# A change to a kernel

A Trainium2 kernel in raw Bass. Each change is traced through the code before it is run; then its result is given, and at the end why.

## The inputs

From the reference program:

~~~python
D_MODEL = 1024
BATCH = 1
SEQ = 512
DEPTH = 2
CHUNK = 64
N_A = DEPTH // 2
N_B = DEPTH - N_A
CONV_WIDTH = 3
N_HEADS = 16
HEAD_DIM = D_MODEL // N_HEADS
D_FF = -(-8 * D_MODEL // (3 * 256)) * 256
Q_BLOCK = 128
N_MOD = 6
LN_EPS = 1e-5
DEEPNORM_ALPHA = (2.0 * DEPTH) ** 0.25
DEEPNORM_BETA = (8.0 * DEPTH) ** -0.25
DEPTH_2 = 1
MLA_HEADS = 4
QK_NOPE = 128
QK_ROPE = 64
V_HEAD = 128
Q_LORA = 256
KV_LORA = 256
QK_HEAD = QK_NOPE + QK_ROPE
MLA_WIDTH = MLA_HEADS * V_HEAD
HG_HEADS = 4
HG_DK = 128
HG_DV = 128
HG_FDIM = HG_HEADS * HG_DK
HG_WIDTH = HG_HEADS * HG_DV
D_MIX = MLA_WIDTH + HG_WIDTH
D_FF_2 = -(-8 * D_MODEL // (3 * 256)) * 256
PLE_DIM = 256
ROPE_THETA = 10000.0
EPS = 1e-6
IN_SIZES = (Q_LORA, KV_LORA, QK_ROPE, HG_FDIM, HG_FDIM, HG_FDIM, HG_WIDTH, HG_WIDTH)
D_IN = sum(IN_SIZES)
IN_SPLITS = tuple(int(v) for v in np.cumsum(IN_SIZES)[:-1])
_drawn_inputs = setup_inputs
def setup_inputs(seed=0):
    out = dict(first_inputs(seed))
    for name, value in second_inputs(seed + 1).items():
        if name != "x":
            out[name + "_2"] = value
    return out
def setup_inputs(seed=0):
    import zlib
    import numpy as np
    out = dict(_drawn_inputs(seed))
    spreads = {}
    factors = {'b_ada': 3.555,
     'b_ada_kv': 8.0,
     'w_k': 3.313,
     'w_f': 8.0,
     'b_f': 4.729,
     'attn_w_q': 3.316,
     'g_qa_2': 8.0,
     'g_kva_2': 8.0,
     'g_qn_2': 8.0,
     'g_kn_2': 8.0,
     'lb_param_2': 64.0,
     'g_ple_2': 200.0,
     'g_hgo_2': 8.0,
     'g_ffn_2': 7.414,
     'p_2': 3.195,
     'w_ple_gate_2': 4.554,
     'w_ple_proj_2': 3.2}
    for name, (base, spread) in spreads.items():
        noise = np.random.default_rng([zlib.crc32(name.encode()), seed]).standard_normal(out[name].shape)
        drawn = base * np.exp(spread * noise) if base else spread * noise
        out[name] = __import__('jax').numpy.asarray(drawn.astype(out[name].dtype))
    for name, factor in factors.items():
        out[name] = (out[name] * factor).astype(out[name].dtype)
    return out
~~~

## The kernel

This version passes the check below. Parts that the changes do not touch are left out, as marked.

~~~python
from contextlib import ExitStack
from itertools import zip_longest
import numpy as np
import concourse.bass as bass
from concourse import mybir
F32 = mybir.dt.float32
F32R = mybir.dt.float32r
I32 = mybir.dt.int32
ALU = mybir.AluOpType
ACT = mybir.ActivationFunctionType
P = 128
S = 512
D = 1024
DT = D // P
# ... lines 15 to 28 left out
FIRST_STEPS = 8
C_IDENT, C_ONES, C_MEAN, C_MASK, C_TRIF, C_TRIB, C_ROT, C_RESET, C_FREQ, C_HALF = 0, 128, 256, 384, 512, 576, 640, 768, 1280, 1281
C_COLS = 1283
PAIR_COLS = 4 * P
def constant_table():
# ... lines 34 to 36 left out
    t[:, C_MEAN:C_MEAN + P] = 1 / D
# ... lines 38 to 51 left out
    half, pair = P // 2, np.zeros((P, PAIR_COLS), np.float32)
    for n in range(2):
        rows = slice(n * half, (n + 1) * half)
# ... lines 55 to 59 left out
    def __init__(self, sem, by=1):
        self.sem, self.by, self.n = sem, by, 0
class Marks:
    def __init__(self):
        self.signals, self.table, self.counting = [], {}, True
    def counter(self, sem, by=1):
        self.signals.append(Signal(sem, by))
        return self.signals[-1]
    def mark(self, signal, *event):
        signal.n += signal.by
        if self.counting:
            self.table[event] = (signal, signal.n)
        return signal.sem, signal.by
# ... lines 73 to 76 left out
    def due(self, seen, *events):
        if self.counting:
            return []
        need = {}
        for event in events:
            if event is not None:
                s, n = self.table[event]
                if n > max(seen.get(s, 0), need.get(s, 0)):
                    need[s] = n
        seen.update(need)
        return [(s.sem, n) for s, n in need.items()]
# ... lines 88 to 94 left out
    return home[:, start * S:start * S + n * width].rearrange("p (n w) -> p n w", n=n)
def wide(ap):
    return ap.unsqueeze(2).to_broadcast((P, NCH, CHUNK))
def chunks(ap):
    return ap.rearrange("p (n c) -> p n c", n=NCH)
def program(nc, t, out):
    with ExitStack() as ctx:
        marks = Marks()
        mark, due = marks.mark, marks.due
        signal = lambda name, by=1: marks.counter(ctx.enter_context(nc.semaphore(name)), by)
        small_landed, c_landed, x_landed = (signal(n, 16) for n in ("small_landed", "c_landed", "x_landed"))
        pos_landed, p_landed, wf_landed = (signal(n, 16) for n in ("pos_landed", "p_landed", "wf_landed"))
        pair_landed, forget_stored = signal("pair_landed", 16), signal("forget_stored", 16)
        spill_stored, spill_loaded, keys_stored = (signal(n, 16) for n in ("spill_stored", "spill_loaded", "keys_stored"))
        keys_landed = [signal(f"keys_landed{i}", 16) for i in range(2)]
        forget_landed = [signal(f"forget_landed{i}", 16) for i in range(2)]
        out_stored = signal("out_stored", 16)
        w_landed = [signal(f"w_landed{i}", 16) for i in range(3)]
        mod_landed = [signal(f"mod_landed{i}", 16) for i in range(2)]
        first_landed = [signal(f"first_landed{i}", 16) for i in range(FIRST_STEPS)]
        bank_full, turned_full, sums_full = signal("bank_full"), signal("turned_full"), signal("sums_full")
        scores_full, values_full = signal("scores_full"), signal("values_full")
        hi_cut, act_moved, act_curve = signal("hi_cut"), signal("act_moved"), signal("act_curve")
        act_operand, act_state = signal("act_operand"), signal("act_state")
        lo_cut, dve_bank, dve_stream = signal("lo_cut"), signal("dve_bank"), signal("dve_stream")
        dve_small, dve_operand, dve_mods = signal("dve_small"), signal("dve_operand"), signal("dve_mods")
        dve_state, dve_probs = signal("dve_state"), signal("dve_probs")
        pool_operand, pool_stream, pool_state = signal("pool_operand"), signal("pool_stream"), signal("pool_state")
# ... lines 123 to 137 left out
        X = tiles(x_home, DT)
        oh, off = at("operand_hi", DT * S, F32R)
        ol = at("operand_lo", DT * S, F32R)[0]
        H_hi, H_lo = tiles(oh, DT), tiles(ol, DT)
# ... lines 142 to 156 left out
        vecs = at("vectors", 256, F32)[0]
        mods = at("modulations", 14 * DT, F32)[0]
# ... lines 159 to 164 left out
        B = [ctx.enter_context(nc.psum_tensor(f"bank{i}", [P, S], F32)) for i in range(8)]
        ident, ones, mean_w = (cst[:, c:c + P] for c in (C_IDENT, C_ONES, C_MEAN))
# ... lines 167 to 191 left out
        def vcol(name, i=0, n=1, rows=P):
            c = COLUMN[name] + i
            return vecs[0:rows, c:c + n]
        SEGS = [("w_ada", 0, i) for i in range(6)] + [("w_ada", 1, 0), ("w_ada", 1, 1), ("w_ada_kv", 0, 0),
                ("w_ada_kv", 0, 1)] + [("w_ada", 1, i) for i in (2, 3, 4, 5)]
        STEPS = 4 * len(SEGS)
        first_slot = m_raw + [v for v in (a_home[:, 0:4 * S], a_home[:, 4 * S:8 * S], a_home[:, 8 * S:12 * S],
                                          a_home[:, 12 * S:16 * S], g_home[:, 8 * S:12 * S], g_home[:, 12 * S:16 * S])]
        mod_slot = lambda g: first_slot[g] if g < FIRST_STEPS else m_raw[g % 2]
        def mod_of(*seg):
            n = SEGS.index(seg)
            return mods[:, n * DT:(n + 1) * DT], ("mods", n)
# ... lines 204 to 222 left out
        for j in range(DT // 2):
            for part, name in ((1, "conv_c"), (2, "conv_v"), (0, "conv_b")):
                put_full(name, t["conv_w_in"][0], [part * D + j * COL])
        put_full("conv_out", t["conv_w_out"][0], span(0, D))
        put_ffn("ffn0", t["ffn_w_gate"][0], t["ffn_w_up"][0], t["ffn_w_down"][0])
        put_full("fox_q", t["attn_w_q"][0], span(0, D))
        for c0 in span(0, D):
            put_full("fox_k", t["w_k"], [c0])
            put_full("fox_v", t["w_v"], [c0])
        put_full("fox_o", t["attn_w_o"][0], span(0, D))
# ... lines 233 to 256 left out
        put_full("mix_o", t["w_o_2"][0], span(0, D))
        put_ffn("ffn2", t["w_gate_2"][0], t["w_up_2"][0], t["w_down_2"][0])
        put_plain("ple_proj", t["w_ple_proj_2"][0], 0, 2, 0, 1024)
        put_full("ple_gate", t["w_ple_gate_2"][0], span(0, D))
# ... lines 261 to 292 left out
        mod_c = cols[:, 30 * DT:31 * DT]
        RR, R = slice(0, ROPE), slice(0, FOX_HEADS)
        cw = lambda j, d: vcol("conv_w", j * DT + d)
        xn = view(g_home, 0, TT, D)
# ... lines 297 to 307 left out
        v_nat = [g_home[:, n * S:n * S + D] for n in (8, 10, 20, 22)]
# ... lines 309 to 368 left out
        rk_of = lambda h: X[6 + h % 2]
# ... lines 370 to 383 left out
        class Scan:
# ... lines 385 to 394 left out
            def before(self, h):
# ... lines 396 to 400 left out
        forward = Scan(0, X[0:6], B[6], B[7], 0)
        backward = [Scan(1, home, B[6 * (1 - h % 2)], B[6 * (1 - h % 2) + 1], 1 + h % 3)
                    for h, home in enumerate((X[0:6], A[0:6], A[6:12], X[0:6]))]
# ... lines 404 to 445 left out
        o_nat = view(g_home, 4, TT, D)
        def sync_program(e):
# ... lines 448 to 458 left out
            def load_mod(g):
                if g >= STEPS or g < loaded["mod"]:
                    return
                loaded["mod"] += 1
                name, layer, i = SEGS[g // 4]
                q = g % 4
                src = t[name][layer] if name == "w_ada" else t[name]
                src = src.rearrange("(p k) n -> p k n", k=DT)[:, 2 * q:2 * q + 2, i * GS:(i + 1) * GS]
                if g >= FIRST_STEPS:
                    for s in due(seen, ("mod_used", g - 2 if g >= FIRST_STEPS + 2 else g - FIRST_STEPS)):
                        e.wait_ge(*s)
                e.dma_start(mod_slot(g).rearrange("p (k n) -> p k n", k=2), src).then_inc(
                    *mark(first_landed[g] if g < FIRST_STEPS else mod_landed[g % 2], "mod", g))
            def load_forget(p):
                for s in due(seen, ("forget_stored",), ("fox_max", p - 2, 2) if p >= 2 else ("mods", len(SEGS) - 1)):
                    e.wait_ge(*s)
                for hh in range(2):
                    e.dma_start(fox_fb(p, hh), forget_sums[2 * p + hh:2 * p + hh + 1, :].to_broadcast((P, S))).then_inc(
                        *mark(forget_landed[p % 2], "forget", p))
            def load_keys(pair):
                for s in due(seen, ("keys_stored",), ("spilled",), ("mla_max", TT - 1) if pair else None):
                    e.wait_ge(*s)
# ... lines 481 to 493 stand in the diff
            for i in range(N):
                if i == where["z_cq"][0]:
                    for s in due(seen, ("rms_low", 0, DT - 1)):
                        e.wait_ge(*s)
                    e.dma_start(pos_i, t["positions_2"].to_broadcast((P, S))).then_inc(*mark(pos_landed, "pos"))
                    for s in due(seen, ("x_normed", DT - 1), ("rms_full", 0, DT - 1), ("rms_sq", 0, DT - 1)):
                        e.wait_ge(*s)
# ... lines 501 to 519 left out
                load_mod(FIRST_STEPS + i + 1)
# ... lines 521 to 529 left out
                        load_forget(p)
            for i in range(TT):
                for s in due(seen, ("o", i, 0), ("o", i, 1)):
                    e.wait_ge(*s)
                e.dma_start(out[0, i * P:(i + 1) * P, :], o_nat[:, i, :]).then_inc(*mark(out_stored, "out"))
            for s in due(seen, ("out",)):
                e.wait_ge(*s)
# ... lines 537 to 543 stand in the diff
                ins.then_inc(*mark(sums_full, "mod_sum", seg))
            def take(i):
                g = FIRST_STEPS + i
                if g % 4 == 0 and 2 <= g // 4 - 1 < len(SEGS):
                    mod_sum(g // 4 - 1)
            def product(i, hi, lo, hi_of, lo_of, start=True, stop=True, order=None, before=()):
                _, kt, n, _ = plan[i]
                wh, wl, pos = w_tile(i, False), w_tile(i, True), place_of[i]
                order = list(order or range(kt))
                for k in order:
                    for b in range(n // P):
                        bank, c = bank_at(pos + b)[:, :], slice(b * P, (b + 1) * P)
                        first, last = start and k == order[0], k == order[-1]
                        for s in due(seen, ("hi", i), hi_of(k), emptied(pos + b) if first else None,
                                     *(before if first else ())):
                            e.wait_ge(*s)
                        e.matmul(bank, wh[:, k, c], hi[k], start=first, stop=False)
                        for s in due(seen, ("lo", i)):
                            e.wait_ge(*s)
                        e.matmul(bank, wl[:, k, c], hi[k], start=False, stop=False)
                        for s in due(seen, lo_of(k)):
                            e.wait_ge(*s)
                        ins = e.matmul(bank, wh[:, k, c], lo[k], start=False, stop=stop and last)
                        if last and stop:
                            ins.then_inc(*mark(bank_full, "full", pos + b))
                        elif last and b == n // P - 1:
                            ins.then_inc(*mark(bank_full, "half", i))
                if stop:
                    marks.table[("used", i)] = marks.table[("full", pos + n // P - 1)]
                else:
                    marks.table[("used", i)] = marks.table[("half", i)]
            def product_tokens(i, hi_of, lo_of):
                wh, wl, pos = w_tile(i, False), w_tile(i, True), place_of[i]
                for ti in range(TT):
                    bank, c = bank_at(pos + ti)[:, 0:COL], slice(ti * P, (ti + 1) * P)
                    for s in due(seen, ("hi", i), ("lo", i), emptied(pos + ti)):
                        e.wait_ge(*s)
                    for k in range(DT):
                        for s in due(seen, hi_of(k), lo_of(k)):
                            e.wait_ge(*s)
                        e.matmul(bank, H_hi[k][:, c], wh[:, k, :], start=k == 0, stop=False)
                        e.matmul(bank, H_hi[k][:, c], wl[:, k, :], start=False, stop=False)
                        ins = e.matmul(bank, H_lo[k][:, c], wh[:, k, :], start=False, stop=k == DT - 1)
# ... lines 587 to 602 left out
            def ln_sums(n):
                parts = ((x_total, x_squares, ("total", n, 5), ("sq_added", n, 5)),
                         (X[6], sq_ring[1], ("shifted", n, 6), ("sq", n, 6)), (X[7], sq_ring[0], ("shifted", n, 7), ("sq", n, 7)))
                for i, (x, x2, x_ready, x2_ready) in enumerate(parts):
                    last = i == 2
                    for s in due(seen, x_ready, (("vecs",), ("centred", 0, DT - 1), ("fox_o_lo", FOX_PAIRS - 1), ("centred", 2, DT - 1))[n]):
# ... lines 609 to 618 left out
            def residual(name, parts, hi, lo, hi_of, lo_of, n_ln=None, order=None):
                for c, i in enumerate(where[name]):
# ... lines 621 to 624 left out
                    product(i, hi[k0:], lo[k0:], lambda k: hi_of(k0 + k), lambda k: lo_of(k0 + k), h == 0, h == parts - 1, order)
                    if c == 2 * parts - 1 and n_ln is not None:
                        ln_mean(n_ln)
            def ffn(name, n_ln, hi_of, lo_of):
                for part in range(2):
                    for j, g, u in ffn_chunks(name, part)[0]:
                        take(g)
                        product(g, H_hi, H_lo, hi_of, lo_of)
                        take(u)
                        product(u, H_hi, H_lo, hi_of, lo_of)
                    residual(f"{name}_down{part}", 2, G_hi, G_lo, lambda f: ("ghi", name, FFN_PARTS[part][0] + f),
                             lambda f: ("glo", name, FFN_PARTS[part][0] + f), n_ln if part == 1 else None)
            for s in due(seen, ("small",), ("cleared",)):
                e.wait_ge(*s)
# ... lines 639 to 651 stand in the diff
                for name in ("conv_c", "conv_v", "conv_b"):
                    i = where[name][j]
                    take(i)
                    product(i, H_hi, H_lo, h0, l0_, before=[("x_moved", DT - 1)])
            residual("conv_out", 1, G_hi, G_lo, lambda f: ("ghi", "conv", f), lambda f: ("glo", "conv", f), 0)
            ln_sums(0)
            ffn("ffn0", 1, lambda k: ("h", "ln", 0, k), lambda k: ("hlo", "ln", 0, k))
            ln_sums(1)
            for i in where["fox_q"]:
                take(i)
                product(i, H_hi, H_lo, lambda k: ("h", "ln", 1, k), lambda k: ("hlo", "ln", 1, k))
            h_kv, l_kv = (lambda k: ("h", "kv", k)), (lambda k: ("hlo", "kv", k))
            for k in range(DT):
                wh, wl = (w[:, k * P:(k + 1) * P] for w in (fgate_hi, fgate_lo))
                for s in due(seen, ("fgate",), h_kv(k), ("centred", 1, DT - 1)):
                    e.wait_ge(*s)
                e.matmul(B[6][:, :], wh, H_hi[k], start=k == 0, stop=False)
                e.matmul(B[6][:, :], wl, H_hi[k], start=False, stop=False)
                for s in due(seen, l_kv(k)):
                    e.wait_ge(*s)
                ins = e.matmul(B[6][:, :], wh, H_lo[k], start=False, stop=k == DT - 1)
            ins.then_inc(*mark(sums_full, "forget_in"))
            take(where["fox_k"][0])
            product(where["fox_k"][0], H_hi, H_lo, h_kv, l_kv)
# ... lines 676 to 678 left out
            def fox_scores(p, x):
                start = 0
                for i in FOX_TILES[x]:
                    n = (i + 1) * P
                    for hh in range(2):
                        r = slice(FOX_DIM * hh, FOX_DIM * hh + FOX_DIM)
# ... lines 685 to 690 left out
                for i in FOX_TILES[x]:
                    n = (i + 1) * P
                    for half in range(2):
                        for hh in range(2):
                            r = slice(FOX_DIM * hh, FOX_DIM * hh + FOX_DIM)
# ... lines 696 to 701 left out
            def fox_turn(p, x):
                last = (p, x - 1) if x else (p - 1, 2)
                before = [("fox_pt", *last, hh) for hh in range(2)] if p or x else [("normed", 1, DT - 1)]
                for hh in range(2):
                    bank, c = (turn_bank[0], 2 * P * hh) if x == 2 else (turn_bank[hh], 0)
                    for i in FOX_TILES[x]:
                        for j in range(i + 1):
                            for s in due(seen, ("prob", p, hh, i), *before):
                                e.wait_ge(*s)
                            ins = e.transpose(bank[:, c:c + P], fox_probs(hh, i)[:, j * P:(j + 1) * P], ident)
                            c += P
                    ins.then_inc(*mark(turned_full, "fox_turned", p, x, hh))
            def fox_values(p):
                for j in range(TT):
                    for hh in range(2):
                        r, h = slice(FOX_DIM * hh, FOX_DIM * hh + FOX_DIM), 2 * p + hh
# ... lines 718 to 723 left out
            def fox_unit(i, b, ks):
                name, pos = plan[i][0], place_of[i] + b
                wh, wl = w_tile(i, False), w_tile(i, True)
                for k in ks:
# ... lines 728 to 730 left out
                    if name == "fox_v":
                        bank, c = bank_at(pos)[:, 0:COL], slice(b * P, (b + 1) * P)
                        for s in due(seen, ("lo", i)):
                            e.wait_ge(*s)
                        e.matmul(bank, H_hi[k][:, c], wh[:, k, :], start=first, stop=False)
                        e.matmul(bank, H_hi[k][:, c], wl[:, k, :], start=False, stop=False)
                        ins = e.matmul(bank, H_lo[k][:, c], wh[:, k, :], start=False, stop=last)
                    else:
                        bank, c = bank_at(pos)[:, :], slice(b * P, (b + 1) * P)
                        hi, lo = (O_hi, O_lo) if name == "fox_o" else (H_hi, H_lo)
# ... lines 741 to 760 left out
            for i in where["fox_o"][2:]:
                product(i, O_hi, O_lo, lambda k: ("fox_o_hi", k), lambda k: ("fox_o_lo", k))
# ... lines 763 to 777 left out
            def z_product(name, j=0):
                i = where[name][j]
                take(i)
                product(i, H_hi, H_lo, hz, lz)
            def turn_by(x, bank, event, *before):
                for s in due(seen, *before):
# ... lines 784 to 821 left out
            def mla_values_in(ti):
                pos, c = place_of[CKV] + TT + ti, slice(ti * P, (ti + 1) * P)
# ... lines 824 to 861 left out
            e.transpose(B[6][0:HT, P:2 * P], mla_r[:, HT:2 * HT], ident).then_inc(*mark(turned_full, "keys_turned"))
            z_product("z_ff", 0)
            bank_left = lambda n: ("emptied", max(pos for pos in range(place_of[mla_first]) if bank_line[pos] == n))
            def mla_scores(u):
                q = slice(u % TT * P, (u % TT + 1) * P)
# ... lines 867 to 870 left out
                for hh, h in enumerate(heads_of(u)):
                    r = slice(ROPE * hh, ROPE * hh + ROPE)
# ... lines 873 to 904 left out
            def mix_unit(c, b, k):
                i = where["mix_o"][c]
                bank, cc = bank_at(place_of[i] + b)[:, :], slice(b * P, (b + 1) * P)
# ... lines 908 to 915 left out
            def rec_pairs(sc, h):
                w = sc.way
                for n in range(NCH):
                    r, c = slice(CHUNK * (n % 2), CHUNK * (n % 2) + CHUNK), slice(n * CHUNK, (n + 1) * CHUNK)
                    o = slice(n // 2 * CHUNK, n // 2 * CHUNK + CHUNK)
# ... lines 921 to 926 left out
                for i in range(TT):
                    ins = e.transpose(sc.odd[:, i * P:(i + 1) * P], sc.el[:, i * P:(i + 1) * P], ident)
                ins.then_inc(*mark(turned_full, "rec_turned", w, h))
            def rec_old(sc, h):
                if sc.fwd:
                    return [("fwd_moved", h - 1), ("rec_chain", 0, h - 1)] if h else [("keys_moved",), ("mods", len(SEGS) - 1)]
# ... lines 933 to 937 left out
            def rec_states(sc, h):
                w = sc.way
                for n in range(NCH):
                    r = slice(CHUNK * (n % 2), CHUNK * (n % 2) + CHUNK)
# ... lines 942 to 945 left out
            def rec_output(sc, h):
                w = sc.way
                for i in range(TT):
                    c = slice(i * P, (i + 1) * P)
# ... lines 950 to 952 left out
                    before = [n for n in (2 * i, 2 * i + 1) if n != sc.order[0]]
                    for n in before:
                        c = slice(n * CHUNK, (n + 1) * CHUNK)
                        ins = e.matmul(sc.even[:, c], sc.state(h, n), sc.bs[:, c], start=False, stop=n == before[-1], skip_group_check=True)
# ... lines 957 to 989 left out
            for c, i in enumerate(where["mix_o"]):
                product(i, mix_hi, mix_lo, mix_event(("mla_hi", "rhi")), mix_event(("mla_lo", "rlo")), c >= 2, True,
# ... lines 992 to 1002 left out
            for k in range(2):
                for i in range(TT):
                    for s in due(seen, ("p",), ("emptied", place_of[where["mix_o"][-1]] + 1)):
                        e.wait_ge(*s)
                    ins = e.transpose(B[6 + k][:, i * P:(i + 1) * P], view(e_home, 0, TT, 2 * P)[:, i, k * P:(k + 1) * P], ident)
# ... lines 1008 to 1011 left out
            for d in range(DT):
                if d == DT // 2:
                    rms_spread(2)
                pos, c = place_of[i] + d, slice(d * P, (d + 1) * P)
# ... lines 1016 to 1025 left out
            for i in where["ple_gate"]:
                take(i)
                product(i, H_hi, H_lo, lambda k: ("h", "rms", 2, k), lambda k: ("rms_low", 2, k))
            for i in range(TT):
                for half in range(2):
                    n = 2 * i + half
                    for m in range(4):
# ... lines 1033 to 1035 left out
                        ins = e.transpose(B[n % 4][:, m * P:(m + 1) * P], X[d][:, i * P:(i + 1) * P], ident)
                    ins.then_inc(*mark(turned_full, "o_turned", i, half))
        def scalar_program(e):
            seen = {}
            cuts = [0]
            def cut(i):
                if i >= N or i < cuts[0]:
                    return
                cuts[0] += 1
                n = plan[i][1] * plan[i][2]
                for s in due(seen, ("w", i), ("used", i - 2) if i >= 2 else None, ("lo", i - 2) if i >= 2 else None):
                    e.wait_ge(*s)
                e.activation(w_hi[i % 2][:, 0:n], w_raw[i % 3][:, 0:n], ACT.Copy).then_inc(*mark(hi_cut, "hi", i))
            def take(i):
                cut(i)
                cut(i + 1)
            def empty(pos, dst, func, event, *before, scale=1.0):
                for s in due(seen, ("full", pos), *before):
                    e.wait_ge(*s)
                e.activation(dst, bank_at(pos)[:, :], func, scale=scale).then_inc(*mark(act_moved, *event))
                marks.table[("emptied", pos)] = marks.table[event]
            def split(dst, src, event, *before):
                for s in due(seen, *before):
                    e.wait_ge(*s)
                e.activation(dst, src, ACT.Copy).then_inc(*mark(act_operand, *event))
            def operand_hi(event, d, a, b, *before):
                for s in due(seen, *before):
                    e.wait_ge(*s)
                e.activation(H_hi[d], X[d], ACT.Identity, scale=a[:, d:d + 1], bias=b[:, d:d + 1]).then_inc(
                    *mark(act_operand, *event, d))
            def square(dst, src, event, *before):
                for s in due(seen, *before):
# ... lines 1068 to 1071 left out
            def ln_gather(n, d):
                if d == 2:
# ... lines 1074 to 1076 left out
                    e.activation(x_shift, B[4][:, :], ACT.Copy, scale=D / (2 * P)).then_inc(*mark(act_moved, "shift", n))
                for i in range(0 if d == 2 else d, d + 1) if d >= 2 else ():
                    dst = x_squares if i == 0 else sq_ring[(i - 1) % 2]
                    square(dst, X[i], ("sq", n, i), ("shifted", n, i), sq_free(n, i))
# ... lines 1081 to 1084 left out
            def residual(name, parts, n_ln=None, rms=None):
                for c, i in enumerate(where[name]):
                    take(i)
                    if c % parts == parts - 1:
                        for d in (2 * (c // parts), 2 * (c // parts) + 1):
                            if n_ln is not None:
                                ln_gather(n_ln, d)
                            if rms is not None:
                                square(x_squares if d == 0 else sq_ring[(d - 1) % 2], X[d], ("sq", "rms", rms, d), ("x_added", name, d),
# ... lines 1094 to 1107 left out
                                  hidden_free(name, part, f))
                    residual(f"{name}_down{part}", 2, n_ln if part == 1 else None, rms if part == 1 else None)
            for s in due(seen, ("c",)):
                e.wait_ge(*s)
            e.activation(c_act[:, :], c_act[:, :], ACT.Silu).then_inc(*mark(act_curve, "c_act"))
            e.dma_start(cst[:, :], t["constants"][:, 0:C_COLS]).then_inc(*mark(small_landed, "small"))
            for s in due(seen, ("cleared",)):
# ... lines 1115 to 1128 stand in the diff
                for b in range(2):
                    empty(place_of[i] + b, gate_ring[(2 * j + b) % 4], ACT.Copy, ("conv_gate", 2 * j + b),
                          ("conv_u", 2 * j + b - 4) if j >= 2 else ("hlo", "conv", DT - 1))
                take(where["conv_v"][j])
                take(where["conv_b"][j])
                for b in range(2):
                    d = 2 * j + b
                    split(G_hi[d], conv_ring[d % 2], ("ghi", "conv", d), ("conv_y", d))
            residual("conv_out", 1, 0)
            def ln_operand(n, sets=True):
                ln_root(n)
                if sets:
                    for d in range(DT):
                        operand_hi(("h", "ln", n), d, col_at(n, 0), col_at(n, 1), ("normed", n, d), ("ln_cols", n))
# ... lines 1143 to 1148 left out
            for s in due(seen, ("mods", len(SEGS) - 1)):
                e.wait_ge(*s)
            e.dma_start(pair_raw[:, 0:PAIR_COLS], t["constants"][:, C_COLS:C_COLS + PAIR_COLS]).then_inc(*mark(pair_landed, "pair_raw"))
            for j, i in enumerate(where["fox_q"]):
                if j == 2:
                    for s in due(seen, ("wf",), ("ln_sums", 1)):
                        e.wait_ge(*s)
                    e.activation(fgate_hi[:, :], wf_flat, ACT.Copy).then_inc(*mark(act_operand, "fgate_hi"))
                take(i)
                for b in range(2):
                    empty(place_of[i] + b, Q[2 * j + b], ACT.Copy, ("q_moved", 2 * j + b), scale=FOX_DIM ** -0.5)
            for d in range(DT):
                operand_hi(("h", "kv"), d, col_at(1, 2), col_at(1, 3), ("used", where["fox_q"][-1]), ("kv_cols",))
# ... lines 1162 to 1173 left out
            e.activation(pair_r[:, :], pair_raw[:, 0:PAIR_COLS], ACT.Copy).then_inc(*mark(act_operand, "pair_masks"))
            def fox_key(j, b):
                empty(place_of[where["fox_k"][j]] + b, K[2 * j + b], ACT.Copy, ("k_moved", 2 * j + b))
            def fox_value_in(j, ti):
# ... lines 1178 to 1180 left out
                e.activation(v_nat[ti][:, j * COL:(j + 1) * COL], bank_at(pos)[:, 0:COL], ACT.Copy).then_inc(*mark(act_moved, "emptied", pos))
# ... lines 1182 to 1196 left out
            def fox_move(p, x):
                for s in due(seen, ("fox_turned", p, x, 1 if x == 2 else 0), ("fox_value", p - 1) if p else ("f_scan",)):
                    e.wait_ge(*s)
                if x == 2:
                    dst = e_home[:, 12 * S:20 * S].rearrange("p (h j q) -> p h j q", h=2, j=TT)[:, :, 0:2, P:2 * P]
                    ins = e.activation(dst, turn_bank[0][:, :].rearrange("p (h j q) -> p h j q", h=2, j=2), ACT.Copy)
                else:
                    c = 0
                    for i in FOX_TILES[x]:
                        ins = e.activation(probt_view(0)[:, 0:i + 1, i * P:(i + 1) * P],
                                           turn_bank[0][:, c:c + (i + 1) * P].rearrange("p (j q) -> p j q", j=i + 1), ACT.Copy)
                        c += (i + 1) * P
                ins.then_inc(*mark(act_moved, "fox_pt", p, x, 0))
            for step in FOX:
# ... lines 1211 to 1227 left out
                elif step[0] == "values":
# ... lines 1229 to 1231 left out
                    e.activation(O_hi[p], value_bank(p)[:, :], ACT.Copy).then_inc(*mark(act_operand, "fox_o_hi", p))
# ... lines 1233 to 1236 left out
            for d in range(DT):
                square(rms_wide[d % 4], X[d], ("rms_sq", 0, d), ("x_normed", d), ("rms_sums", 0, d - 4) if d >= 4 else ("ln_sums", 3))
# ... lines 1239 to 1242 left out
            def rms_operand(n):
                for d in range(DT):
                    split(H_hi[d], full_ring[d % 3], ("h", "rms", n, d), ("rms_full", n, d))
            rms_root(0, "rms_root")
            rms_operand(0)
            def keep(name, j, bufs, func, event, *before):
                i = where[name][j]
                take(i)
                for b in range(2):
                    empty(place_of[i] + b, bufs[2 * j + b], func, (event, 2 * j + b), *before)
            keep("z_cq", 0, lat[0:2], ACT.Copy, "lat", ("mods", len(SEGS) - 1))
# ... lines 1254 to 1274 left out
            for b in range(2):
                empty(place_of[i] + b, lat[2 + b], ACT.Copy, ("lat", 2 + b))
# ... lines 1277 to 1284 left out
            empty(place_of[i], kr, ACT.Copy, ("kr",))
            latent_root(1)
            latent_split(0)
            def value_in(j):
                i = where["z_v"][j]
                take(i)
                for ti in range(TT):
# ... lines 1292 to 1294 left out
                    e.activation(v2[:, ti, j * COL:(j + 1) * COL], bank_at(pos)[:, 0:COL], ACT.Copy).then_inc(
                        *mark(act_moved, "emptied", pos))
# ... lines 1297 to 1310 left out
            for ti in range(TT):
                empty(place_of[CKV] + TT + ti, v_mla[ti], ACT.Copy, ("v_mla", ti))
# ... lines 1313 to 1325 left out
            def rec_logs(sc, h):
                w, old = sc.way, sc.before(h)
# ... lines 1328 to 1330 left out
            def rec_exps(sc, h):
                w, old = sc.way, sc.before(h)
# ... lines 1333 to 1349 left out
            def z_out(i, b):
# ... lines 1351 to 1353 left out
                if b == 0:
                    empty(place_of[i], dst[n], ACT.Copy, ("z_moved", i))
                else:
# ... lines 1357 to 1359 left out
                    e.activation(dst[n], dst[n], func).then_inc(*mark(act_moved, event, n))
# ... lines 1361 to 1369 left out
            for step in MIXER:
# ... lines 1371 to 1380 left out
                elif step[0] == "turn" and step[2] == 0:
# ... lines 1382 to 1384 left out
                    e.activation(mla_pt(0), B[4][:, :], ACT.Copy).then_inc(*mark(act_moved, "mla_pt", u, 0))
                elif step[0] == "out":
# ... lines 1387 to 1389 left out
                    e.activation(pair_cols(gh, u), B[5][:, 0:2 * P].rearrange("p (h n) -> p h n", h=2), ACT.Copy).then_inc(
                        *mark(act_operand, "mla_hi", u))
                elif step[0] == "rec":
# ... lines 1393 to 1398 left out
                    elif stage == "mask":
                        for s in due(seen, ("rec_turned", way, h), ("rec_el", way, h)):
                            e.wait_ge(*s)
                        e.activation(sc.kk, sc.odd[:, :], ACT.Copy).then_inc(*mark(act_state, "rec_kt", way, h))
                    elif stage == "added" and sc.fwd:
                        for s in due(seen, ("rec_out", 0, h)):
                            e.wait_ge(*s)
                        e.activation(ff[h], sc.even[:, :], ACT.Copy).then_inc(*mark(act_moved, "fwd_moved", h))
# ... lines 1407 to 1416 left out
            for k in range(2):
                for s in due(seen, ("p_turned", k), ("rms_sums", 2)):
                    e.wait_ge(*s)
                e.activation(full_ring[k], B[6 + k][:, :], ACT.Copy).then_inc(*mark(act_moved, "p_moved", k))
# ... lines 1421 to 1424 left out
            for d in range(DT):
                empty(place_of[i] + d, E[2 + d], ACT.Copy, ("proj", d))
# ... lines 1427 to 1433 left out
            for i in range(TT):
                for s in due(seen, ("o_turned", i, 1), ("used", where["ffn2_down1"][-1])):
                    e.wait_ge(*s)
                e.activation(o_nat[:, i, S:2 * S], B[(2 * i + 1) % 4][:, :], ACT.Copy).then_inc(*mark(act_moved, "o", i, 1))
        def vector_program(e):
            seen = {}
            cuts = [0]
            def cut(i):
                if i >= N or i < cuts[0]:
                    return
                cuts[0] += 1
                n = plan[i][1] * plan[i][2]
                for s in due(seen, ("w", i), ("hi", i), ("used", i - 2) if i >= 2 else None):
                    e.wait_ge(*s)
                e.tensor_tensor(w_lo[i % 2][:, 0:n], w_raw[i % 3][:, 0:n], w_hi[i % 2][:, 0:n].bitcast(F32), ALU.subtract).then_inc(
                    *mark(lo_cut, "lo", i))
            def mod_add(seg):
                name, layer, i = SEGS[seg]
                c = COLUMN["b_ada"] + (layer * 6 + i) * DT if name == "w_ada" else COLUMN["b_ada_kv"] + i * DT
                for s in due(seen, ("mod_sum", seg), ("vecs",)):
                    e.wait_ge(*s)
                e.tensor_tensor(mods[:, seg * DT:(seg + 1) * DT], B[7][:, 0:DT], vecs[:, c:c + DT], ALU.add).then_inc(
                    *mark(dve_mods, "mods", seg))
            def mod_step(g):
                if g < STEPS:
                    acc, q = m_acc[g // 4 % 2], g % 4
                    for kk in range(2):
                        w, ck = mod_slot(g)[:, kk * GS:(kk + 1) * GS], c_act[:, 2 * q + kk:2 * q + kk + 1]
                        if q == 0 and kk == 0:
                            for s in due(seen, ("mod", g), ("c_act",), ("mod_sum", g // 4 - 2) if g >= 8 else None):
                                e.wait_ge(*s)
                            e.tensor_scalar(acc[:, :], w, ck, None, ALU.mult).then_inc(*mark(dve_mods, "mod_half", g))
                        else:
                            for s in due(seen, ("mod", g), ("mod_half", g) if kk else ("mod_used", g - 1)):
# ... lines 1468 to 1474 stand in the diff
                cut(i + 1)
                mod_step(FIRST_STEPS + i)
            def small(dst, event, emit_ready, a, s1, op0, s2=None, op1=None):
                for s in due(seen, *emit_ready):
                    e.wait_ge(*s)
                if op1 is None:
                    e.tensor_scalar(dst, a, s1, None, op0).then_inc(*mark(dve_small, *event))
# ... lines 1482 to 1487 left out
            def modulation(n, c, g, b, scale, shift, event):
                (sc, sc_event), (sh, sh_event) = mod_of(*scale), mod_of(*shift)
                small(col_at(n, c), (event, "one"), [sc_event, ("vecs",)], sc, 1.0, ALU.add)
                pair(col_at(n, c + 1), (event, "b"), [(event, "one")], col_at(n, c), b, ALU.mult)
                pair(col_at(n, c), (event, "g"), [(event, "b")], col_at(n, c), g, ALU.mult)
                pair(col_at(n, c + 1), (event,), [(event, "g"), sh_event], col_at(n, c + 1), sh, ALU.add)
            def ln_columns(n):
# ... lines 1495 to 1500 left out
                small(col_at(n, 4), ("stream_g", n), [], g, ALPHA, ALU.mult)
                small(col_at(n, 5), ("stream_cols", n), [], b, ALPHA, ALU.mult)
            def operand_lo(event, d, tag):
                for s in due(seen, ("h", *tag, d), ("operand", *tag, d)):
                    e.wait_ge(*s)
                e.tensor_tensor(H_lo[d], full_ring[d % 3], H_hi[d].bitcast(F32), ALU.subtract).then_inc(*mark(dve_operand, *event, d))
            def diagonals(dst, r, event, *ready):
                for s in due(seen, *ready):
                    e.wait_ge(*s)
                for i in range(TT):
                    ins = e.tensor_scalar(dst[:, i * P:(i + 1) * P], ident, r[:, i:i + 1], None, ALU.mult)
                ins.then_inc(*mark(dve_small, *event))
            def newton(r, v, w, event, ready):
                pair(w, (event, "a", *ready[1:]), [ready], r, r, ALU.mult)
                pair(w, (event, "b", *ready[1:]), [(event, "a", *ready[1:])], w, v, ALU.mult)
                small(w, (event, "c", *ready[1:]), [(event, "b", *ready[1:])], w, -0.5, ALU.mult, 1.5, ALU.add)
                pair(r, (event, *ready[1:]), [(event, "c", *ready[1:])], r, w, ALU.mult)
            def ln_gather(n, d):
                name = LN_STREAM[n][0]
                if d == 1:
                    for s in due(seen, ("x_added", name, 0), ("x_added", name, 1)):
                        e.wait_ge(*s)
                    e.tensor_tensor(x_total, X[0], X[1], ALU.add).then_inc(*mark(dve_stream, "ln_pair", n))
                for i in range(0 if d == 2 else d, d + 1) if d >= 2 else ():
                    for s in due(seen, ("shift", n), ("x_added", name, i), ("ln_pair", n)):
                        e.wait_ge(*s)
                    e.tensor_tensor(X[i], X[i], x_shift, ALU.subtract).then_inc(*mark(dve_stream, "shifted", n, i))
            def normalise(n):
                v, r, w, mu = (stat[:, 4 * i:4 * i + TT] for i in range(4))
                small(mu, ("ln_mu", n), [("ln_sums", n), ("diag", "ln", n - 1) if n else None], B[5][:, 0:TT], 1.0 / D, ALU.mult)
                small(v, ("ln_stat", n), [], B[5][:, TT:2 * TT], 1.0 / D, ALU.mult, LN_EPS, ALU.add)
                pair(w, ("ln_mu2", n), [("ln_mu", n)], mu, mu, ALU.mult)
                pair(v, ("ln_var0", n), [("ln_mu2", n)], v, w, ALU.subtract)
                small(v, ("ln_var", n), [("ln_var0", n)], v, LN_EPS, ALU.max)
                def centre(d):
                    for s in due(seen, ("ln_sums", n), ("shifted", n, d)):
                        e.wait_ge(*s)
                    e.tensor_tensor(X[d], X[d], B[6][:, :], ALU.subtract).then_inc(*mark(dve_stream, "centred", n, d))
# ... lines 1539 to 1545 left out
                for d in range(DT):
                    for s in due(seen, ("spread", "ln", n), ("centred", n, d)):
                        e.wait_ge(*s)
                    e.tensor_tensor(X[d], X[d], B[4][:, :], ALU.mult).then_inc(*mark(dve_stream, "normed", n, d))
# ... lines 1550 to 1555 left out
            def residual(name, parts, gate=None, gate_event=None, n_ln=None, x_ready=None):
                for c, i in enumerate(where[name]):
                    take(i)
                    if c % parts == parts - 1:
                        for b in range(2):
# ... lines 1561 to 1563 left out
                            if gate is None:
                                ins = e.tensor_tensor(X[d], bank_at(pos)[:, :], X[d], ALU.add)
                            else:
                                ins = e.scalar_tensor_tensor(out=X[d], in0=bank_at(pos)[:, :], scalar=gate[:, d:d + 1], in1=X[d],
# ... lines 1568 to 1572 left out
            def ffn(name, seg=None, n_ln=None, x_ready=None):
                count = 0
                for part in range(2):
# ... lines 1576 to 1583 left out
                            e.tensor_tensor(prod_ring[count % 4], bank_at(pos)[:, :], gate_ring[count % 4], ALU.mult).then_inc(
                                *mark(dve_bank, "prod", name, count))
                            marks.table[("emptied", pos)] = marks.table[("prod", name, count)]
                            count += 1
                    gate, gate_event = mod_of(*seg) if seg else (None, None)
                    down = f"{name}_down{part}"
                    residual(down, 2, gate, gate_event, n_ln if part else None,
# ... lines 1591 to 1603 stand in the diff
            for d in range(DT):
                operand_lo(("hlo", "conv"), d, ("conv",))
            for j in range(DT // 2):
                take(where["conv_c"][j])
                i = where["conv_v"][j]
                take(i)
                for b in range(2):
                    d, pos = 2 * j + b, place_of[i] + b
                    u, c = u_ring[d % 2], conv_ring[d % 2]
                    for s in due(seen, ("full", pos), ("conv_gate", d), ("ghi", "conv", d - 2) if j else None,
                                 ("glo", "conv", d - 2) if j else None, ("conv_2", d - 2) if j else None):
# ... lines 1615 to 1732 left out
            def rms_root(n):
                v, r = stat[:, 0:TT], stat[:, TT:2 * TT]
                small(v, ("rms_var", n), [("rms_sums", n), ("diag", "ln", 3)], B[5][:, 0:TT], 1.0 / D, ALU.mult, RMS_EPS, ALU.add)
# ... lines 1736 to 1739 left out
            def rms_operand(n, gain, x_ready):
                for d in range(DT + 1):
                    if d < DT:
# ... lines 1743 to 1745 left out
                        e.scalar_tensor_tensor(out=full_ring[d % 3], in0=X[d], scalar=gain[:, d:d + 1], in1=B[4][:, :], op0=ALU.mult,
                                               op1=ALU.mult).then_inc(*mark(dve_stream, "rms_full", n, d))
                    if d % 2 == 0 and d > 0:
                        for s in due(seen, ("h", "rms", n, d - 1), ("rms_full", n, d - 1)):
                            e.wait_ge(*s)
                        e.tensor_tensor(H_lo[d - 1], full_ring[(d - 1) % 3], H_hi[d - 1].bitcast(F32), ALU.subtract).then_inc(
# ... lines 1752 to 1785 left out
            pair(lmax, ("l_max",), [("vecs",)], l0, l1, ALU.max)
# ... lines 1787 to 1793 left out
            small(oml, ("lower",), [("l_low",)], low, -1.0, ALU.mult, 1.0, ALU.add)
            def latent_root(half):
                v, r = stat[:, 0:TT], stat[:, TT:2 * TT]
                small(v, ("lat_var", half), [("lat_sums", half)], B[5][:, 0:TT], 1.0 / (2 * P), ALU.mult, RMS_EPS, ALU.add)
# ... lines 1798 to 1808 left out
            def rotated(x, bank, event, turned, before=None):
                for s in due(seen, turned, ("sin",), before):
# ... lines 1811 to 1999 left out
            for j, i in enumerate(where["ple_gate"]):
                take(i)
                for b in range(2):
# ... lines 2003 to 2008 left out
                    e.tensor_tensor(X[d], X[d], gate_ring[d % 4], ALU.add).then_inc(*mark(dve_stream, "x_last", d))
# ... lines 2010 to 2013 left out
        def gpsimd_program(e):
            seen = {}
            def operand(tag, d, a, b, *ready):
                for s in due(seen, ("hlo", *tag, d - 3) if d >= 3 else None, *ready):
                    e.wait_ge(*s)
                e.tensor_scalar(full_ring[d % 3], X[d], a[:, d:d + 1], b[:, d:d + 1], ALU.mult, ALU.add).then_inc(
                    *mark(pool_operand, "operand", *tag, d))
            def affine(n):
                for d in range(DT):
# ... lines 2023 to 2025 left out
                    e.tensor_scalar(X[d], X[d], col_at(n, 4)[:, d:d + 1], col_at(n, 5)[:, d:d + 1], ALU.mult, ALU.add).then_inc(
# ... lines 2027 to 2056 left out
            sh, sh_event = mod_of("w_ada", 0, 0)
            for d in range(DT):
                operand(("conv",), d, mod_c, sh, ("mod_c",), sh_event, ("x_moved", d))
            for d in range(DT):
                for s in due(seen, ("h", "conv", d), ("operand", "conv", d)):
                    e.wait_ge(*s)
                e.tensor_scalar(X[d], X[d], ALPHA, None, ALU.mult).then_inc(*mark(pool_stream, "x_alpha", d))
# ... lines 2064 to 2092 left out
            for d in range(DT):
                for s in due(seen, ("normed", 3, d)):
                    e.wait_ge(*s)
                e.tensor_scalar(X[d], X[d], g[:, d:d + 1], b[:, d:d + 1], ALU.mult, ALU.add).then_inc(*mark(pool_stream, "x_normed", d))
# ... lines 2097 to 2179 left out
~~~

## The check

Each version is built for the chip and then run in the instruction-level simulator with its race detector on. The run must end, and the outputs must be finite and agree with the reference within bounds. A version can fail by a data race, a semaphore race, a deadlock, NaN or inf, wrong values, a read of memory that it has not written, or a refusal by the build. The simulator fills memory that was never written with NaN and refuses most reads of bytes that still belong to an earlier tile. The race detector takes semaphore waits and drains, with what follows from them, as order. Queue order serves between TensorE's matmuls and transposes, except in the row-tile case below; on another engine it does not order a compute instruction's write after an earlier compute instruction's read, whatever the distance. It also counts as data races, when nothing orders them, two engines on one PSUM bank and 32-partition quadrant, reads included; two matmuls from different row tiles of one tiling mode into one bank and quadrant; and two Pool instructions in which different Q7 cores both read or both write the same 16 partitions, the cores being counted from each operand's start partition. A wait on an engine's compute instruction covers its earlier compute instructions. Most reads of SBUF or PSUM bytes last written under another tensor's name are refused, padding included.

## Change 1, to the kernel above

~~~diff
--- before.py
+++ after.py
@@ -481,13 +481,11 @@
                 for h in (2 * pair, 2 * pair + 1):
                     e.dma_start(rk_of(h), key_scales[h:h + 1, :].to_broadcast((P, S))).then_inc(*mark(keys_landed[pair], "rk", pair))
             e.dma_start(c_act[:, :], t["c"].rearrange("a (p k) -> (a p) k", k=DT)).then_inc(*mark(c_landed, "c"))
-            for g in range(3):
+            for g in range(FIRST_STEPS):
                 load_mod(g)
-            e.dma_start(xn, t["x"].rearrange("a (i p) d -> p (a i) d", p=P)).then_inc(*mark(x_landed, "x"))
-            for s in due(seen, ("small",)):
-                e.wait_ge(*s)
-            for g in range(3, FIRST_STEPS):
-                load_mod(g)
+            for half in range(2):
+                c = slice(half * D // 2, (half + 1) * D // 2)
+                e.dma_start(xn[:, :, c], t["x"].rearrange("a (i p) d -> p (a i) d", p=P)[:, :, c]).then_inc(*mark(x_landed, "x", half))
             for i in range(3):
                 load_w(i)
             load_mod(FIRST_STEPS)
@@ -537,7 +535,7 @@
         def tensor_program(e):
             seen = {}
             def mod_sum(seg):
-                for s in due(seen, ("mod_used", 4 * seg + 3), ("mods", seg - 1) if seg else ("vecs",), ("small",)):
+                for s in due(seen, ("mod_used", 4 * seg + 3), ("mods", seg - 1) if seg else None, ("small",)):
                     e.wait_ge(*s)
                 for j in range(DT):
                     ins = e.matmul(B[7][:, j:j + 1], m_acc[seg % 2][:, j * P:(j + 1) * P], ones_col, start=True, stop=True)
@@ -639,13 +637,13 @@
             for table in range(2):
                 ins = e.transpose(B[6][:, table * P:(table + 1) * P], rowbuf[table][:, 0:P], ident)
             ins.then_inc(*mark(turned_full, "vecs_turned"))
+            mod_sum(0)
             for d in range(DT):
-                for s in due(seen, ("x",), ("x_moved", d - 4) if d >= 4 else None):
+                for s in due(seen, ("x", d // (DT // 2)), ("x_moved", d - 4) if d >= 4 else None):
                     e.wait_ge(*s)
                 for i in range(TT):
                     ins = e.transpose(B[d % 4][:, i * P:(i + 1) * P], xn[:, i, d * P:(d + 1) * P], ident)
                 ins.then_inc(*mark(turned_full, "x_turned", d))
-            mod_sum(0)
             mod_sum(1)
             h0, l0_ = (lambda k: ("h", "conv", k)), (lambda k: ("hlo", "conv", k))
             for j in range(DT // 2):
@@ -1115,14 +1113,16 @@
                 e.wait_ge(*s)
             for dst, src in SMALL:
                 e.dma_start(dst, src).then_inc(*mark(small_landed, "small"))
-            for d in range(DT):
-                for s in due(seen, ("x_turned", d)):
-                    e.wait_ge(*s)
-                e.activation(X[d], B[d % 4][:, :], ACT.Copy).then_inc(*mark(act_moved, "x_moved", d))
-            cut(0)
             sh, sh_event = mod_of("w_ada", 0, 0)
-            for d in range(DT):
-                operand_hi(("h", "conv"), d, mod_c, sh, ("mod_c",), sh_event, ("x_moved", d))
+            for d in range(DT + 3):
+                if d < DT:
+                    for s in due(seen, ("x_turned", d)):
+                        e.wait_ge(*s)
+                    e.activation(X[d], B[d % 4][:, :], ACT.Copy).then_inc(*mark(act_moved, "x_moved", d))
+                if d == DT - 2:
+                    cut(0)
+                if d >= 3:
+                    operand_hi(("h", "conv"), d - 3, mod_c, sh, ("mod_c",), sh_event, ("x_moved", d - 3))
             for j in range(DT // 2):
                 i = where["conv_c"][j]
                 take(i)
@@ -1468,7 +1468,7 @@
                                 e.wait_ge(*s)
                             e.scalar_tensor_tensor(out=acc[:, :], in0=w, scalar=ck, in1=acc[:, :], op0=ALU.mult, op1=ALU.add).then_inc(
                                 *mark(dve_mods, "mod_used" if kk else "mod_half", g))
-                if g % 4 == 0 and (g == 4 or 12 <= g <= STEPS):
+                if g % 4 == 0 and 12 <= g <= STEPS:
                     mod_add(g // 4 - 1)
             def take(i):
                 cut(i)
@@ -1591,13 +1591,13 @@
                              (lambda d: ("x_added", f"{name}_down0", d)) if part else x_ready)
             for b in rowbuf:
                 e.memset(b[:, 0:P], 0.0).then_inc(*mark(dve_small, "cleared"))
-            for g in range(4):
+            for g in range(FIRST_STEPS - 1):
                 mod_step(g)
             for s in due(seen, ("vecs_turned",)):
                 e.wait_ge(*s)
             e.tensor_copy(vecs[:, :], B[6][:, 0:2 * P]).then_inc(*mark(dve_small, "vecs"))
-            for g in range(4, FIRST_STEPS):
-                mod_step(g)
+            mod_add(0)
+            mod_step(FIRST_STEPS - 1)
             mod_add(1)
             small(mod_c, ("mod_c",), [("mods", 1)], mod_of("w_ada", 0, 1)[0], 1.0, ALU.add)
             cut(0)
~~~

### Trace

1. The hunks in order.
 - Sync, start: eight `load_mod` calls run back to back and the wait on `("small",)` goes. The load of `xn` becomes two DMAs of 512 columns per token tile, both counted on `x_landed`, as events `("x", 0)` and `("x", 1)`.
 - Tensor, `mod_sum`: the seg 0 wait on `("vecs",)` goes. Bank B[7].
 - Tensor, start: `mod_sum(0)` moves ahead of the x transposes, and transpose d waits on `("x", d // 4)`. Banks B[0..3] and B[7].
 - Scalar, start: the copies into X[d] and the `operand_hi` calls are interleaved at distance 3, and `cut(0)` sits at d == 6.
 - Vector, `mod_step`: the g == 4 `mod_add(0)` goes.
 - Vector, start: `mod_step` 0..6, the `vecs` copy, `mod_add(0)`, `mod_step(7)`, `mod_add(1)`.

2. The eight early loads. `mod_slot(g)` is `first_slot[g]` for g < 8: two `m_raw` slots, four slices of `a_home` (0 to 16·S) and two of `g_home` (8·S to 16·S). Each load has its own `first_landed[g]`, so no two share a count. `xn = view(g_home, 0, TT, D)` covers 4·1024 = 4096 = 8·S columns, that is 0 to 8·S, and the last two slots start at 8·S. They meet at the edge and do not overlap. Did the dropped `small` wait protect a slot? What else lies in `a_home` at the start is left out. A slot shared with `rowbuf` would have needed a wait on `vecs_turned`, not on `small`, since the transposes read `rowbuf` after `small`; no printed line shows an overlap.

3. The order of the sync queue after that: c, mods 0..7, two x halves, three weights, then `load_mod(8)`, which waits on `("mod_used", 0)`. That mark comes from Vector's `mod_step(0)`, which needs `("mod", 0)` and `("c_act",)`, both obtainable with no later sync load. No cycle here.

4. The x halves and their counter. `x_landed` is made by `signal(n, 16)`, one semaphore. `mark(x_landed, "x", half)` does `signal.n += signal.by` and sets `self.table[event] = (signal, signal.n)`. Half 0 therefore gets 16 and half 1 gets 32. The two `e.dma_start(xn[:, :, c], ...)` calls are consecutive in the loop, and no wait stands between them.

5. The waits, by hand. For d = 0, `due(seen, ("x", 0), ...)` gives x_landed >= 16. For d = 1, 2, 3, `seen` already has 16 and nothing is emitted. For d = 4, `("x", 1)` gives x_landed >= 32, and for d = 7 nothing more is needed from x. The destination has 128 partitions, so each DMA spreads over up to 16 SDMA engines, each posting a part of the 16.

6. Can x_landed reach 16 with half 0 incomplete? Both DMAs are in flight together. The Trainium skill's page "DMA: Bandwidth & Descriptors" states that completion is not FIFO per issuing engine, and that when two DMAs in flight share a semaphore, the wait for the earlier one can pass on the later one's increments. For example, 15 increments of half 0 plus one of half 1 make 16 while eight partitions of half 0 are still missing. On each single SDMA engine the increments may well land in turn, but nothing orders the 16 engines. Does anything else delay the second DMA until the first is consumed? The only PE read of half 0 is the transpose `xn[:, i, d * P:(d + 1) * P]`, d = 0..3, and sync waits for none of it. The wait at 16 can be met by different increments. The suspicion holds.

7. Comparison with the other shared counters, to see whether this is the kernel's own pattern. `small_landed` takes many DMAs, but all carry the same event `("small",)`, so the table holds the last total and the waits ask for that total. `keys_landed[pair]` and `forget_landed[p % 2]` also have one event for a group. `mod_landed[g % 2]` has intermediate counts, yet `load_mod(g)` waits on `("mod_used", g - 2)` first, so the earlier load is finished and consumed. The wait at 32 in step 5 is a full total and is sound. Only the wait at 16 is a partial count with both DMAs outstanding.

8. `mod_sum(0)` without `vecs`. It writes B[7], while `vecs` is copied from B[6], so Vector reading B[6] beside PE writing B[7] is on different banks. `m_acc[0]` is complete by `("mod_used", 3)`. The bias is added in `mod_add(0)`, which waits on `("vecs",)` itself. `mod_sum(1)` waits on `("mods", 0)`, so Vector has read B[7] before it is rewritten. This closes.

9. Vector and PE, for a cycle. Vector runs `mod_step` 0..6, then waits on `vecs_turned`. PE emits that after `small` and `cleared`, before `mod_sum(0)`. `mod_sum(0)` then needs `mod_used` 3, already issued on Vector. `mod_add(0)` needs `mod_sum` 0. `mod_sum(1)` needs `mod_used` 7, which follows `mod_add(0)`. No cycle. The dropped g == 4 call leaves exactly one `mod_add(0)`; g = 8 gives none, g = 12 gives `mod_add(2)`, as before.

10. Scalar interleaving, for a cycle. At d = 3, X[3] is copied before `operand_hi(0)`, which waits on `mod_c`. `mod_c` needs `mods` 1, hence `mod_sum(1)`, which PE reaches after transposes 0..7. Transpose 7 waits on `("x_moved", 3)`, already issued. Distance 3 is just enough, and PE goes on. At d = 6, `cut(0)` waits on `("w", 0)`, loaded without a dependence on Scalar's later work. Vector's `cut(0)` needs `("hi", 0)` and comes after `mod_c`, so the waits run one way. At d = 8, 9, 10 the loop issues operands 5, 6, 7, the last.

11. Sharing of X[d]. Scalar's `operand_hi` reads X[d-3] after its own `x_moved` wait. Pool's `ALPHA` write waits on `("h", "conv", d)` and its own `operand`, so the write follows both reads. It closes.

12. Weighing. The riskiest remaining schedule, Scalar against PE at d = 3, closes with the `x_moved` 3 line. The fault that stands is x_landed >= 16 with two DMAs outstanding on that semaphore, met at the first x transpose. It is present in every schedule as an ambiguous wait, whatever the actual landing order. A stale read of `xn` would be its consequence, but the ambiguous wait itself is what the check names. The forecast is a semaphore race on `x_landed`.

Verdict before the run: it fails with a semaphore race (chance of passing: 7 in 100).

### Result

The version failed with a semaphore race.

~~~text
SemaphoreRace: PE (I-777) waits for semaphore $102 x_landed >= 16, which can be met by SP (I-92) (incremented it to 16) and also by SP (I-93) (incremented it to 32): on hardware the wait may pass after either.
~~~

## Trying a fix

Steps 5 and 6 of the trace found this fault. The race on $102 is PE's `x_landed >= 16`, for `("x", 0)`, while SP's I-92 (half 0, to 16) and I-93 (half 1, to 32) are both outstanding. Each half needs its own count.

~~~diff
--- before.py
+++ after.py
@@ -109,5 +109,5 @@
         keys_landed = [signal(f"keys_landed{i}", 16) for i in range(2)]
         forget_landed = [signal(f"forget_landed{i}", 16) for i in range(2)]
-        out_stored = signal("out_stored", 16)
+        out_stored, x_late_landed = signal("out_stored", 16), signal("x_late_landed", 16)
         w_landed = [signal(f"w_landed{i}", 16) for i in range(3)]
         mod_landed = [signal(f"mod_landed{i}", 16) for i in range(2)]
@@ -486,5 +486,6 @@
             for half in range(2):
                 c = slice(half * D // 2, (half + 1) * D // 2)
-                e.dma_start(xn[:, :, c], t["x"].rearrange("a (i p) d -> p (a i) d", p=P)[:, :, c]).then_inc(*mark(x_landed, "x", half))
+                e.dma_start(xn[:, :, c], t["x"].rearrange("a (i p) d -> p (a i) d", p=P)[:, :, c]).then_inc(
+                    *mark(x_late_landed if half else x_landed, "x", half))
             for i in range(3):
                 load_w(i)
~~~

Half 0 alone now brings `x_landed` to 16 and half 1 alone brings `x_late_landed` to 16. The transposes at d = 0 and d = 4 each wait for a full, unshared count, and both loads stay in flight together. The patch adds one semaphore and no wait, so no cycle. What remains is a second fault hidden behind the first: likely only a slot of the early loads, whose homes rest partly on left-out lines. A pass is expected. Chance of passing: 86 in 100.

The patched version passed the check.

The pass confirms that separate counts for the two halves of `xn` remove the race, and that no second fault was hidden behind it. The patch cures the fault and adds no wait, so both loads may still be in flight together; it gives up only one more semaphore. The pass does not prove the early loads or the interleaving on a chip, and the patched version was not run on a chip.

## Why change 1 failed

The deciding rule is on the Trainium skill's page "DMA: Bandwidth & Descriptors": a DMA posts its 16 in parts, from engines that finish independently, so a wait for at least a count shows that the DMAs it counts have landed only if no increment from a DMA that it does not count can arrive before theirs are complete. Before the change, one DMA filled `xn`, and 16 was the whole count. On a chip. The same page reports partitions still reading stale under this pattern on trn2, gone once each buffer in flight had its own semaphore, so a chip would likely be harmed too.

The trace in hindsight. The forecast was right, and by the true cause. Steps 4 to 6 decided it.

Step 7 has a false detail: "`load_mod(g)` waits on `("mod_used", g - 2)` first". For g = 8 and 9 the wait is on `g - FIRST_STEPS`, that is 0 and 1; `g - 2` starts at g = 10. Its conclusion stands, since loads 8 and 9 are the first on their semaphores.

Step 2 rested partly on the left-out contents of `a_home`, and step 10's claim about `("w", 0)` on the left-out `load_w`. The patched version changes neither those early loads nor the interleaving, so its pass supports both steps in the program as run, without showing the left-out lines.

To carry over. When one DMA is split into two that keep a shared semaphore, check whether any wait asks for the first part's count while the second may be in flight; give each its own semaphore, wait only for the full total, or issue the second only after a wait for the first.
